# A change to a kernel

A Trainium2 kernel in raw Bass. Each change is traced through the code before it is run; then its result is given, and at the end why.

## The inputs

From the reference program:

~~~python
D_MODEL = 2048
BATCH = 1
SEQ = 512
DEPTH = 1
DEC_BATCH = 1
DEC_SEQ = 32
PAST_LEN = 128
CHUNK = 64
LEFT_CHUNKS = 8
WINDOW = LEFT_CHUNKS * CHUNK
BAND = (LEFT_CHUNKS + 1) * CHUNK
HEAD_DIM = 128
D_A = D_MODEL // 2
N_HEADS_A = D_A // HEAD_DIM
D_M = D_MODEL // 4
N_HEADS_M = D_M // HEAD_DIM
N_MEM = 256
D_RNN = D_MODEL // 4
N_RNN_BLOCKS = 8
RNN_BLOCK = D_RNN // N_RNN_BLOCKS
CONV_B = 4
LRU_C = 8.0
D_FF = 3 * D_MODEL
CONV_F = 3
REL_CLIP = 256
EPS = 1e-6
D_MIX = D_A + D_M + D_RNN
D_IN = 3 * D_A + D_M + 2 * D_RNN
SPLITS = (D_A, 2 * D_A, 3 * D_A, 3 * D_A + D_M, 3 * D_A + D_M + D_RNN)
NEG = -1e30
kernel_name = 'hybrid_stream_chunk_encoder'
~~~

The reference program's inputs, by name, type and shape:

~~~text
x_prompt: float32 [1, 512, 2048]
x_sample: float32 [1, 32, 2048]
cache_a_k: float32 [1, 1, 128, 8, 128]
cache_a_v: float32 [1, 1, 128, 8, 128]
cache_mem_k: float32 [1, 1, 256, 4, 128]
cache_mem_v: float32 [1, 1, 256, 4, 128]
cache_b_conv: float32 [1, 1, 3, 512]
state_b_h: float32 [1, 1, 512]
cache_f_conv: float32 [1, 1, 2, 12288]
mem_prompt: float32 [1, 256, 2048]
g_attn: float32 [1, 2048]
w_in: float32 [1, 2048, 4608]
g_q_a: float32 [1, 128]
g_k_a: float32 [1, 128]
rel_table: float32 [1, 8, 513]
g_q_m: float32 [1, 128]
g_k_m: float32 [1, 128]
g_mem: float32 [1, 2048]
w_mem_kv: float32 [1, 2048, 1024]
conv_b_w: float32 [1, 4, 512]
conv_b_b: float32 [1, 512]
w_rg_a: float32 [1, 8, 64, 64]
b_rg_a: float32 [1, 512]
w_rg_i: float32 [1, 8, 64, 64]
b_rg_i: float32 [1, 512]
lru_lambda: float32 [1, 512]
w_out: float32 [1, 2048, 2048]
g_ffn: float32 [1, 2048]
w_up: float32 [1, 2048, 12288]
conv_f_w: float32 [1, 3, 12288]
conv_f_b: float32 [1, 12288]
w_down: float32 [1, 6144, 2048]
~~~

## The kernel

This version passes the check below. Parts that the changes do not touch are left out, as marked.

~~~python
from contextlib import ExitStack
import concourse.bass as bass
from concourse import mybir
ALU = mybir.AluOpType
ACT = mybir.ActivationFunctionType
F32 = mybir.dt.float32
F32R = mybir.dt.float32r
P = 128
D = 2048
KT = D // P
SEQ, DEC = 512, 32
ROWS = SEQ + DEC
HALF = ROWS // 2
BODY = SEQ - HALF
N_MEM = 256
HA, HM = 8, 4
D_A, D_M, D_RNN = HA * P, HM * P, 512
RT = D_RNN // P
PAST = 128
# ... lines 20 to 34 left out
Q_TILES = SEQ // P
TILES = Q_TILES + 1
# ... lines 37 to 90 left out
def encoder(nc, xT, memT, cache_kT, cache_v, cache_mkT, cache_mv, params, rel_table, w_in,
            w_mem_kv, w_rg_a, w_rg_i, w_out, w_up, w_down,
            yT, kT_out, vT_out, mkT_out, mvT_out, b_conv_out, b_h_out, f_conv_out):
    with ExitStack() as ctx:
        def sb(name, shape, dt=F32):
            return ctx.enter_context(nc.sbuf_tensor(name, shape, dt))
        def sem(name):
            return ctx.enter_context(nc.semaphore(name))
        up_w = ROWS + 2 * (CF - 1)
        UP_W = up_w + DEC
# ... lines 101 to 104 left out
        rows = sb("rows", [P, KT, ROWS])
# ... lines 106 to 115 left out
        rstd = sb("rstd", [P, 2, HALF])
        eps = sb("eps", [P, 1])
        zero = sb("zero", [P, 1])
        mean_rows = sb("mean_rows", [P, P])
        f_last = sb("f_last", [P, 2 * FT, 4])
        overlay = nc.sbuf_base
        def place(cursor, name, shape, dt=F32):
            size = 4
            for n in shape[1:]:
                size *= n
            t = nc.alloc_sbuf_tensor_at(name, shape, dt, offset=overlay + cursor[0])
            cursor[0] += -(-size // 32) * 32
            return t
        at_a = [0]
        ident = place(at_a, "ident", [P, P])
        mean_head = place(at_a, "mean_head", [P, P], F32R)
        z = place(at_a, "z", [P, 2, HALF])
        behind_z = list(at_a)
        sq_high = place(at_a, "sq_high", [P, 2, HALF], F32R)
        sq_low = place(at_a, "sq_low", [P, 2, HALF], F32R)
        sq, sd = place(behind_z, "sq", [P, 2, HALF]), place(behind_z, "sd", [P, 2, HALF])
        vT = place(at_a, "vT", [P, ROWS])
        memk = place(at_a, "memk", [P, HM, N_MEM])
        v_low_at = overlay + at_a[0]
        memv = place(at_a, "memv", [P, HM, 2, P])
# ... lines 141 to 148 stand in the diff
        prob.append(place(at_a, "prob_s", [P, N_MEM]))
        bias = place(at_a, "bias", [P, 2, SEQ])
        assert overlay + at_a[0] >= mem_x_at + 4 * KT * N_MEM
        past = place(at_a, "past", [P, 2, 4, P])
        prob_low_at = overlay + at_a[0]
        rg = place(at_a, "rg", [P, 2, RT, P])
        xb = place(at_a, "xb", [P, ROWS + 2 * (CB - 1)])
        scale_q = place(at_a, "scale_q", [P, 2])
        lam = place(at_a, "lam", [P, 7, RT])
        row_max = place(at_a, "row_max", [P, TILES])
        row_neg = place(at_a, "row_neg", [P, TILES])
        row_sum = place(at_a, "row_sum", [P, TILES])
        row_inv = place(at_a, "row_inv", [P, TILES])
        b_last = place(at_a, "b_last", [P, RT, 2 * (CB - 1)])
        h_last = place(at_a, "h_last", [P, RT, 2])
        assert overlay + at_a[0] <= nc.sbuf_top, (at_a, nc.sbuf_top - overlay)
        def over(name, shape, offset, dt=F32):
            return nc.alloc_sbuf_tensor_at(name, shape, dt, offset=offset)
        v_high = over("v_high", [P, Q_TILES, P], v_rows_at, F32R)
        v_turned = over("v_turned", [P, Q_TILES, P], v_low_at)
        v_low = over("v_low", [P, Q_TILES, P], v_low_at, F32R)
        prob_high = over("prob_high", [P, 10 * P], probT_at_a, F32R)
        prob_turned = over("prob_turned", [P, 10 * P], prob_low_at)
        prob_low = over("prob_low", [P, 10 * P], prob_low_at, F32R)
        assert 4 * 10 * P <= 4 * (2 * RT * P + ROWS + 2 * (CB - 1))
        form = K8 * HALF * 4
        assert overlay + 6 * form <= nc.sbuf_top, nc.sbuf_top - overlay
        b_forms = over("b_forms", [P, 3, 2, K8, HALF], overlay, F32R)
        bh, bl = b_forms[:, :, 0], b_forms[:, :, 1]
        s1_first = over("s1_first", [P, K8 * P], overlay + 5 * form)
        sum1 = over("sum1", [P, ROWS], overlay + 5 * form + 4 * K8 * P)
        sq1 = over("sq1", [P, ROWS], overlay + 5 * form + 4 * K8 * P + 4 * ROWS)
        t3h, t3l, t2h, t2l, t1h, t1l, t4h, t4l = (
            over(f"t{n}", [P, K8, HALF], x_at + n * form, F32R) for n in range(8))
        quarter = [over("pair0", [P, 4, K8 * P], raw_at), over("pair1", [P, 4, K8 * P], rows_at)]
        ring_h = over("ring_h", [P, 3, K8 * P], wh_at, F32R)
        ring_l = over("ring_l", [P, 3, K8 * P], wl_at, F32R)
        s1_buf = over("s1_buf", [P, K8 * P], wh_at + 12 * K8 * P)
        kept_a, kept_b, kept_c = (over(f"kept_{n}", [P, HALF], wl_at + 12 * K8 * P + 4 * HALF * c)
                                  for c, n in enumerate("abc"))
        u_at = rows_at + 16 * K8 * P + 256
        fb = over("fb", [P, 6, HALF], u_at)
        ub = over("ub", [P, 3 * up_w + 2 * cv_w], u_at + 24 * HALF)
        assert u_at + 24 * HALF + 4 * (3 * up_w + 2 * cv_w) <= rows_at + KT * ROWS * 4
        val_at, gate_at = (0, up_w), 2 * up_w
        vbuf = [ub[:, a:a + up_w] for a in val_at]
        gbuf = ub[:, gate_at:gate_at + up_w]
        gate_act = ub[:, 3 * up_w:3 * up_w + cv_w]
        rstd_pad = ub[:, 3 * up_w + cv_w:3 * up_w + 2 * cv_w]
        h_even, h_odd = rstd[:].rearrange("p c n -> p (c n)"), fb[:, 0:2, :].rearrange("p c n -> p (c n)")
        slot_size = 8 * K6 * HALF
        slot_at = [overlay, overlay + slot_size, x_at + 3 * slot_size, x_at + 2 * slot_size, x_at,
                   x_at + slot_size, x_at + 4 * slot_size, overlay + 2 * slot_size,
                   overlay + 3 * slot_size, u_at]
        fh = [over(f"fh{n}", [P, K6, HALF], a, F32R) for n, a in enumerate(slot_at)]
        fl = [over(f"fl{n}", [P, K6, HALF], a + slot_size // 2, F32R) for n, a in enumerate(slot_at)]
        fr = [over(f"fr{n}", [P, K6, HALF], a + slot_size // 2) for n, a in enumerate(slot_at)]
        pair1_d = over("pair1_d", [P, 4, K6 * P], rows_at)
        stage = [over("stage0", [P, 2, ROWS], rows_at + 16 * K6 * P),
                 over("stage1", [P, 2, ROWS], x_at + 5 * slot_size)]
# ... lines 209 to 215 stand in the diff
        first_w = over("first_w", [P, KT, 3, P], raw_at)
        mem_w = [first_w[:, :, n, :] for n in range(3)]
        mem_w += [over(f"mem_w{n + 3}", [P, KT, P], a + 64 * P * half) for n, (a, half) in
                  enumerate(((wh_at, 1), (wh_at, 0), (wh_at, 1), (wl_at, 0), (wl_at, 1)))]
        x_sum = past[:].rearrange("p a c n -> p (a c n)")[:, 0:ROWS]
        x_sq = [xb[:, CB - 1:CB - 1 + ROWS], rg[:].rearrange("p g t n -> p (g t n)")[:, 0:ROWS]]
        spread, table = probT[0:HA, 0:EXT], probT[0:HA, EXT:EXT + 2 * REL + 1]
        slots = [ctx.enter_context(nc.psum_tensor(f"out{n}", [P, 2, 512], F32)) for n in range(4)]
        scores, flip = slots[2][:, 0, :], slots[2][:, 1, :]
        means = slots[3]
        ext_dram = nc.dram_tensor("bias_by_distance", [HA, EXT], F32, kind="Internal")
        b11_dram = nc.dram_tensor("h_b11", [FT // 2, P, HALF], F32, kind="Internal")
        fb_dram = nc.dram_tensor("h_forms", [FT // 2, P, 6, HALF], F32, kind="Internal")
        skew_dram = nc.dram_tensor("bias_skewed", [HA, P, SEQ], F32, kind="Internal")
        raw_loaded = [sem("raw_loaded0"), sem("raw_loaded1")]
        hi_split = sem("hi_split")
        lo_split = sem("lo_split")
        tile_ready = sem("tile_ready")
        tile_read = sem("tile_read")
        xhi = sem("xhi")
        xlo = sem("xlo")
        rows_used = sem("rows_used")
        params_in = sem("params_in")
        conv_f_in = sem("conv_f_in")
# ... lines 240 to 249 left out
        gates_in = sem("gates_in")
        consts = sem("consts")
        set_apart = sem("set_apart")
        pool_step = sem("pool_step")
        dve_step = sem("dve_step")
        act_step = sem("act_step")
        mem_w_in = [sem(f"mem_w_in{n}") for n in range(U_QX)]
        first_x_in = sem("first_x_in")
        first_w_in = [sem(f"first_w_in{n}") for n in range(4)]
        mem_squared = sem("mem_squared")
        mem_scaled = sem("mem_scaled")
        x_squared = sem("x_squared")
        x_summed = sem("x_summed")
        sums_ready = sem("sums_ready")
        prepared = sem("prepared")
        lam_ready = sem("lam_ready")
        lam_exp = sem("lam_exp")
        squares = sem("squares")
        squares_low = sem("squares_low")
        means_ready = sem("means_ready")
        roots_ready = sem("roots_ready")
        normed = sem("normed")
        scores_ready = sem("scores_ready")
        logits_ready = sem("logits_ready")
        exps_ready = sem("exps_ready")
        probs_ready = sem("probs_ready")
        flip_ready = sem("flip_ready")
        flip_read = sem("flip_read")
        turned_high = sem("turned_high")
        turned_low = sem("turned_low")
        k_out = sem("k_out")
        v_out = sem("v_out")
        mk_out = sem("mk_out")
        mv_out = [sem("mv_out0"), sem("mv_out1")]
        xb_ready = sem("xb_ready")
        b_tap = sem("b_tap")
        conv_ready = sem("conv_ready")
        gate_ready = sem("gate_ready")
        gate_open = sem("gate_open")
        decay_ready = sem("decay_ready")
        ratio_ready = sem("ratio_ready")
        scale_ready = sem("scale_ready")
        g_gelu = sem("g_gelu")
        mixed = sem("mixed")
        edges = sem("edges")
        spilled = [sem(f"spilled{n}") for n in range(4)]
        x1_squared = sem("x1_squared")
        sums_x1 = sem("sums_x1")
        x1_scaled = sem("x1_scaled")
        x1_hi = sem("x1_hi")
        x1_lo = sem("x1_lo")
        t1_made = sem("t1_made")
        t2_made = sem("t2_made")
        t3_made = sem("t3_made")
        t4_half = sem("t4_half")
        t4_made = sem("t4_made")
# ... lines 306 to 354 left out
        def keys(a, t):
            if a < HM:
                return N_MEM
            return (t + 1) * P if t < Q_TILES else PAST + DEC
        def probT_at(a, t):
            if a < HM:
                return t * N_MEM
            return t * (t + 1) // 2 * P
        def turned(t):
            at = (0, 3 * P, 5 * P, 6 * P)
            for c in range(0, t + 1, 2):
                n = min(2, t + 1 - c)
                step = at[c + 1] - at[c] if n > 1 else P
                yield flip[:, c * P:(c + n) * P].rearrange("p (b n) -> p b n", n=P), at[c] + t * P, n, step
        def blocks(buf, at, n, step):
            return buf[:, at:at + n * step].rearrange("p (b n) -> p b n", n=step)[:, :, 0:P]
        def key_block(buf, c):
            at = (0, 4 * P, 7 * P, 9 * P)[c]
            return buf[:, at:at + (Q_TILES - c) * P]
        def mem_bank(t):
            if t in (4, 5):
                return (scores, means[:, 1, :])[t - 4][:, 0:N_MEM]
            return slots[t % 2][:, t // 2 % 2, 0:N_MEM]
        def mem_vT(n):
            return (vT[:, 0:N_MEM], vT[:, N_MEM:2 * N_MEM], sq[:, 1, 0:N_MEM], sd[:, 1, 0:N_MEM])[n]
# ... lines 380 to 431 left out
        def _(sp):
# ... lines 433 to 465 left out
            def head_loads(h, hr, flips=0, logits=0):
# ... lines 467 to 471 left out
                sp.dma_start(bias[:, h % 2, :], skew_dram.ap()[hr] if isinstance(hr, int) else
                             skew_dram.ap()[bass.ds(hr, 1)].rearrange("o p n -> (o p) n")
                             ).then_inc(bias_in[h % 2], 16)
                if isinstance(hr, int):
                    keys, values = cache_kT[hr], cache_v[:, hr, :]
                else:
                    keys = cache_kT[bass.ds(hr, 1)].rearrange("o p n -> (o p) n")
                    values = cache_v[:, bass.ds(hr, 1), :]
# ... lines 480 to 484 left out
            def store_k(h, hr, more=0):
                sp.wait_ge(normed, N_HEAD + 2 * h + 2 + 2 * more)
                apart(sp, more)
                store(kT_out, hr, kT[:, :], k_out)
            def store_v(h, hr, more=0):
                sp.wait_ge(tile_read, U_HEAD + PER_H * (h + 1) + PER_H * more)
                apart(sp, more)
                store(vT_out, hr, vT[:, :], v_out)
# ... lines 493 to 549 left out
            def period(h, hr, i=0):
                u, more = U_HEAD + PER_H * h, 2 * PER_H * i
                load(u, in_w(hr * P), more)
                if h >= 1:
                    head_loads(h - 1, hr - 1, 2 * PER_A * i, 2 * TILES * i)
                if h >= 2:
                    store_v(h - 2, hr - 2, 2 * i)
                load(u + 1, in_w(hr * P + D_A), more)
                if h == 0:
                    m_past(HM - 1)
                load(u + 2, in_w(hr * P + 2 * D_A), more)
                if h >= 1:
                    store_k(h - 1, hr - 1, 2 * i)
# ... lines 563 to 736 left out
        def _(pool):
# ... lines 738 to 771 left out
            pool.wait_ge(flip_read, flips_before(HM + HA))
# ... lines 773 to 846 left out
        def _(act):
            def hi(u, more=0, tiles=0):
# ... lines 849 to 852 left out
                nc.scalar.copy(wh[:, u % 2, :], raw[:, u % 2, :]).then_inc(hi_split, 1)
            def split_rows(gain, first, end, ready, at=11, between=None, tiles=range(KT)):
                for k in tiles:
                    ready(k)
                    src, dst = rows[:, k, first:end], xh[:, k, first:end]
                    if gain is None:
                        nc.scalar.copy(dst, src).then_inc(xhi, 1)
# ... lines 860 to 872 left out
                    act.wait_ge(normed, n + more)
                if width == ROWS:
                    dst, src = out[:], means[:, :, 0:HALF]
                else:
                    dst, src = out[:, 0, 0:width], means[:, 0, 0:width]
                nc.scalar.activation(dst, src, ACT.Sqrt, bias=eps[:]).then_inc(roots_ready, 1)
            def exps(a, t, more=0):
                act.wait_ge(logits_ready, TILES * a + t + 1 + TILES * more)
                n, w = (P if t < Q_TILES else DEC), keys(a, t)
                nc.scalar.activation(prob[t][0:n, 0:w], prob[t][0:n, 0:w], ACT.Exp,
                                     bias=row_neg[0:n, t:t + 1],
                                     accum_out=row_sum[0:n, t:t + 1]).then_inc(exps_ready, 1)
            def read_prob(a, t, more=0):
                w = flips_before(a) + (2 if a >= HM else 0) + t
                act.wait_ge(flip_ready, w + 1 + PER_A * more)
                at = probT_at(a, t)
                if t < Q_TILES and a < HM:
                    n = keys(a, t)
                    nc.scalar.copy(probT[:, at:at + n], flip[:, 0:n]).then_inc(flip_read, 1)
                elif t < Q_TILES:
                    for src, *where in turned(t):
                        ins = nc.scalar.copy(blocks(prob_turned, *where), src)
                    ins.then_inc(flip_read, 1)
                    act.wait_ge(flip_read, w + 1 + PER_A * more)
                    for src, *where in turned(t):
# ... lines 898 to 908 stand in the diff
                    nc.scalar.copy(v_turned[:], flip.rearrange("p (t n) -> p t n", n=P)).then_inc(flip_read, 1)
                    act.wait_ge(flip_read, flips_before(HM + h) + 1 + PER_A * more)
                    nc.scalar.copy(v_high[:], v_turned[:]).then_inc(turned_high, 1)
                else:
                    nc.scalar.copy(v_rows[0:DEC, Q_TILES, :], flip[0:DEC, 0:P]).then_inc(flip_read, 1)
            def read_output(a, s, slot, more=0):
                w = flips_before(a + 1) - 2 + s
                act.wait_ge(flip_ready, w + 1 + PER_A * more)
                n, at = (SEQ, 0) if s == 0 else (DEC, SEQ)
                dst = rows[:, slot, at:at + n] if isinstance(slot, int) else \
                    rows[:, bass.ds(slot, 1), at:at + n].rearrange("p o n -> p (o n)")
                nc.scalar.copy(dst, flip[:, 0:n]).then_inc(flip_read, 1)
            def memory_head(m, beat):
                if beat == 8:
                    read_output(m, 1, HA + m)
                if beat == 7:
                    read_output(m, 0, HA + m)
                if 2 <= beat < 2 + TILES:
                    read_prob(m, beat - 2)
                if beat < TILES:
                    exps(m, beat)
            def band_head(h, hr, beat, i=0):
                a = HM + h
                if beat in (1, 2):
# ... lines 933 to 940 stand in the diff
                if (beat == 2) != last:
                    return
                if beat == 0:
                    act.wait_ge(xb_ready, j + 1)
                    w, b = col("conv_b_w", (CB - 1) * RT + j), col("conv_b_b", j)
                    chain.link(nc.scalar.activation(xc[:, 0:SEQ], xb[:, CB - 1:CB - 1 + SEQ],
                                                    ACT.Identity, bias=b, scale=w))
                    at = SEQ + 2 * (CB - 1)
                    nc.scalar.activation(xc[:, SEQ:ROWS], xb[:, at:at + DEC], ACT.Identity,
                                         bias=b, scale=w).then_inc(b_tap, 1)
                if beat in (2, 3):
                    n = beat - 2
                    act.wait_ge(gate_ready, 2 * j + n + 1)
                    nc.scalar.activation(halves((ga, gi)[n]), means[:, :, 0:HALF], ACT.Sigmoid,
                                         bias=col(("b_rg_a", "b_rg_i")[n], j)).then_inc(gate_open, 1)
                if beat == 4:
                    act.wait_ge(lam_ready, 1)
                    act.wait_ge(gate_open, 2 * j + 1)
                    chain.link(nc.scalar.activation(dec, ga, ACT.Exp, scale=lam[:, 6, j:j + 1]))
                    nc.scalar.activation(tan, ga, ACT.Tanh, scale=lam[:, 0, j:j + 1]
                                         ).then_inc(decay_ready, 1)
                if beat == 5:
                    act.wait_ge(ratio_ready, j + 1)
                    nc.scalar.activation(tan, tan, ACT.Sqrt, bias=zero[:]).then_inc(scale_ready, 1)
            def head_norm(beat, h, q_or_k, i=0):
                n = N_HEAD + 2 * h + q_or_k
                if beat == 0:
                    square(n, U_HEAD + PER_H * h + q_or_k, 4 * i, 2 * PER_H * i)
                else:
                    root(n, 4 * i)
# ... lines 971 to 981 left out
            def read_mem_v(n):
                act.wait_ge(flip_ready, n + 1)
                nc.scalar.copy(memv[:, n], flip[:, 0:N_MEM].rearrange("p (c n) -> p c n", c=2)
                               ).then_inc(flip_read, 1)
# ... lines 986 to 993 left out
            root(N_MEMROWS, width=N_MEM)
            for u in range(3, U_QX):
                heads = [n for what, n in mem_steps(u) if what == "k"]
                for n in heads:
                    square(N_MEMK + n, n, width=N_MEM)
# ... lines 999 to 1003 left out
                for n in heads:
                    root(N_MEMK + n, width=N_MEM)
# ... lines 1006 to 1034 left out
                    if beat == 5:
                        root(N_QM + m)
                        if m >= 1:
                            recurrence(m - 1, beat)
            for beat in range(12):
                if beat in (4, 8):
                    head_norm(0, 0, beat // 4 - 1)
                if beat in (0, 5, 8):
                    hi(U_HEAD + 1 + beat // 4)
                if beat == 0:
                    memory_head(HM - 2, 8)
                if beat < 9:
                    if beat != 5:
                        recurrence(HM - 1, beat)
                    memory_head(HM - 1, beat)
                    recurrence(HM - 1, beat, True)
                    if beat == 5:
                        head_norm(1, 0, 0)
                        recurrence(HM - 1, beat)
                if beat == 9:
                    head_norm(1, 0, 1)
            def period(h, hr, i=0):
                u, more = U_HEAD + PER_H * h, 2 * PER_H * i
                for beat in range(12):
                    if beat in (4, 8):
# ... lines 1060 to 1068 stand in the diff
                period(2, 2 * i + 2, i)
                period(3, 2 * i + 3, i)
                chain.leave(3)
            def gelu_gate(j):
                act.wait_ge(tile_read, U_GB + j + 1)
                nc.scalar.activation(z[:], z[:], ACT.Gelu_apprx_tanh).then_inc(g_gelu, 1)
            for beat in range(12):
                if beat % 4 == 0:
                    hi(U_GB + 1 + beat // 4)
                band_head(HA - 1, HA - 1, beat)
                if beat in (7, 11):
                    gelu_gate(beat // 4 - 1)
            hi(U_OUT)
            gelu_gate(2)
            def o_ready(k):
                if k == 0:
                    act.wait_ge(rows_used, 1)
                    act.wait_ge(flip_read, flips_before(HM + HA))
                if k == KT // 2:
                    act.wait_ge(tile_ready, U_OUT)
                    gelu_gate(3)
                if k >= HA + HM:
                    act.wait_ge(mixed, k - HA - HM + 1)
            split_rows(None, 0, ROWS, o_ready, 11, lambda: hi(U_OUT + 1))
            def hi_x1(k):
# ... lines 1094 to 1107 left out
            def hi_t(dst, src):
                nc.scalar.copy(dst, src).then_inc(t_hi, 1)
            def hi_op(p, i):
# ... lines 1111 to 1127 left out
                nc.scalar.copy(ring_h[:, n % 3, 0:width(i)], weight_of(p, i)).then_inc(op_hi, 1)
            def keep_a(i):
# ... lines 1130 to 1136 left out
                nc.scalar.copy(kept_a[:], x_bank(i)).then_inc(a_kept, 1)
            def keep_b(i):
# ... lines 1139 to 1141 left out
                nc.scalar.copy(kept_b[:], x_bank(i)).then_inc(b_kept, 1)
            def keep_c(i):
# ... lines 1144 to 1146 left out
                nc.scalar.copy(kept_c[:], x_bank(i)).then_inc(c_kept, 1)
            def past_f(i):
# ... lines 1149 to 1155 left out
                for buf, tile in ((vbuf[i % 2], i), (gbuf, FT + i)):
                    n = 2 * tile + PAR["past_f"]
                    ins = nc.scalar.copy(buf[:, SEQ + CF - 1:SEQ + 2 * (CF - 1)], par[:, n:n + 2])
                ins.then_inc(past_f_in, 1)
            def read_c21(i):
# ... lines 1161 to 1167 left out
                nc.scalar.copy(dst, x_bank(i)).then_inc(c21_read, 1)
            def tap_f(i, gate):
# ... lines 1170 to 1178 left out
                lasts = ub[:, n:n + 2 * (DEC + CF - 1)].rearrange("p (c n) -> p c n", c=2)[:, :, 0:CF - 1]
                nc.scalar.copy(f_last[:, tile, :].rearrange("p (c n) -> p c n", c=2), lasts
# ... lines 1181 to 1245 left out
            def hi_form(g, step):
# ... lines 1247 to 1250 left out
                nc.scalar.copy(fh[n % SLOTS_D][:], fr[n % SLOTS_D][:]).then_inc(form_hi, 1)
# ... lines 1252 to 1289 left out
        def _(dve):
# ... lines 1291 to 1359 left out
            def logits(a, t, more=0):
                n, w = (P if t < Q_TILES else DEC), keys(a, t)
# ... lines 1362 to 1367 left out
                else:
# ... lines 1369 to 1371 left out
                    first = SEQ - w if t < Q_TILES else Q_TILES * P - PAST - P
                    add = bias[0:n, h % 2, first:first + w]
                apart(dve, more)
                link(nc.vector.tensor_tensor_reduce(
                    out=prob[t][0:n, 0:w], in0=scores[0:n, 0:w], in1=add, scale=1.0, scalar=-3e38,
# ... lines 1377 to 1379 left out
            def probs(a, t, more=0):
                n, w = (P if t < Q_TILES else DEC), keys(a, t)
                dve.wait_ge(exps_ready, TILES * a + t + 1 + TILES * more)
                link(nc.vector.reciprocal(row_inv[0:n, t:t + 1], row_sum[0:n, t:t + 1]))
                nc.vector.tensor_scalar(prob[t][0:n, 0:w], prob[t][0:n, 0:w], row_inv[0:n, t:t + 1],
# ... lines 1385 to 1395 left out
            def head(a, beat, more=0):
# ... lines 1397 to 1402 left out
                if a >= HM and 4 <= beat < 4 + Q_TILES:
                    low_prob(a - HM, beat - 4, more)
            def recurrence(j, beat):
                def tap(k):
                    return col("conv_b_w", k * RT + j)
                if beat == 0:
# ... lines 1409 to 1416 left out
                    nc.vector.tensor_tensor(xb[:, at:at + DEC], src[:, 1, BODY:HALF],
# ... lines 1418 to 1422 left out
                    nc.vector.tensor_copy(b_last[:, j, CB - 1:], xb[:, at + DEC - CB + 1:at + DEC]
                                          ).then_inc(xb_ready, 1)
                if beat == 1:
                    dve.wait_ge(b_tap, j + 1)
                    dve.wait_ge(xb_ready, j + 1)
                    for k in range(CB - 2, -1, -1):
# ... lines 1429 to 1431 left out
                        ins = nc.vector.scalar_tensor_tensor(xc[:, SEQ:ROWS], xb[:, at:at + DEC],
# ... lines 1433 to 1477 left out
                link(v.tensor_scalar(L[3], L[3], 1.0 / n, None, ALU.add))
            link(v.tensor_tensor(L[3], L[3], L[4], ALU.mult))
            link(v.scalar_tensor_tensor(L[3], L[3], 2.0, L[2], ALU.mult, ALU.add))
            v.tensor_scalar(L[6], L[3], -8.0, None, ALU.mult)
            v.tensor_scalar(L[0], L[3], 8.0, None, ALU.mult).then_inc(lam_ready, 1)
            dve.wait_ge(table_in, 16)
            flat = Q_TILES * P - 1 - REL
            v.tensor_copy(spread[:, 0:flat], table[:, 2 * REL:2 * REL + 1].to_broadcast([HA, flat]))
            v.tensor_copy(spread[:, flat:EXT], table[:, 2 * REL:2 * REL - (EXT - flat):-1]
                          ).then_inc(spread_ready, 1)
            split_rows(0, "g_attn", 0, ROWS, tiles=x_tiles(2))
            row_factor(N_MEMROWS, sd, N_MEM)
            for u in range(3, U_QX - 1):
                for what, n in mem_steps(u):
                    if what == "k":
                        read_z(n, N_MEMK + n, width=N_MEM)
                    else:
                        read_v(HM + n, n, width=N_MEM)
                split_rows(0, "g_attn", 0, ROWS, tiles=x_tiles(u))
                for what, n in mem_steps(u):
                    if what == "k":
                        normalise(N_MEMK + n, memk[:, n, :], col("g_k_m"), width=N_MEM)
            for what, n in mem_steps(U_QX - 1):
                read_v(HM + n, n, width=N_MEM)
# ... lines 1502 to 1507 stand in the diff
                if m >= 1:
                    for beat in range(4):
                        recurrence(m - 1, beat)
                        if beat == 0:
                            lo(u + 1)
                        head(m - 1, beat)
                if m == 0:
                    row_factor(N_XROWS, sd)
                read_z(u, N_QM + m)
                square_low(u, m)
                if m == 0:
                    lo(u + 2)
                for beat in range(4, 8):
                    if beat == 6:
                        normalise(N_QM + m, q_m[m % 2], scale_q[:, 1:2])
                    if m >= 1:
                        recurrence(m - 1, beat)
                        head(m - 1, beat)
                        if beat == 5:
                            lo(u + 2)
            def period(h, i=0):
                u, more, a = U_HEAD + PER_H * h, 2 * PER_H * i, HM + h - 1
                for beat in range(12):
                    if beat in (4, 8):
# ... lines 1532 to 1540 left out
                    if beat == 6:
                        dve.wait_ge(scores_ready, TILES * (a + 1) + 2 * TILES * i)
                        normalise(N_HEAD + 2 * h, qT[:, :], scale_q[:, 0:1], 4 * i)
                    if beat == 10:
                        if h >= 1:
                            dve.wait_ge(k_out, 16 * h + 32 * i)
                        normalise(N_HEAD + 2 * h + 1, kT[:, :], col("g_k_a"), 4 * i)
# ... lines 1548 to 1586 left out
            def add_mix(m, mm, more=0):
                t = U_OUT + m
                dve.wait_ge(tile_ready, t + 1 + more)
                if isinstance(mm, int):
                    x = halves(rows[:, mm, :])
                else:
                    x = rows[:, bass.ds(mm, 1), :].rearrange("p o (c n) -> p (o c) n", c=2)
# ... lines 1594 to 1890 left out
        def _(pe):
            mm = nc.tensor.matmul
            def products(out, weights, high, low, first, last):
                w_high, w_low = weights
                for c, (dst, hs, ls) in enumerate(zip(out, high, low)):
                    mm(dst, w_high, hs, start=first, stop=False)
                    mm(dst, w_high, ls, start=False, stop=False)
                for c, (dst, hs) in enumerate(zip(out, high)):
                    ins = mm(dst, w_low, hs, start=False, stop=last)
                return ins
            def mem_quarter(u, n):
                for k in range(4 * n, 4 * n + 4):
                    if u == 0:
                        pe.wait_ge(mem_scaled, k + 1)
                    ins = mm(mem_bank(u), mem_w[u][:, k, :], mem_x[:, k, :],
# ... lines 1906 to 1936 left out
            def mean(n, matrix, square, more=0, width=ROWS):
                if n > 0:
                    pe.wait_ge(roots_ready, n + more)
                if width < ROWS:
                    mm(means[:, 0, 0:width], matrix, square[:, 0:width],
                       start=True, stop=True).then_inc(means_ready, 1)
                    return
                for c in range(2):
                    ins = mm(means[:, c, 0:HALF], matrix, square[:, c * HALF:(c + 1) * HALF],
                             start=True, stop=True)
                ins.then_inc(means_ready, 1)
            def flat(ap):
                return ap.rearrange("p c n -> p (c n)")
            def mem_mean(m):
                pe.wait_ge(squares, m + 1)
                mean(N_MEMK + m, mean_head[:].bitcast(F32), sq[:, 0, :], width=N_MEM)
            def head_mean(n, count, more=0):
                pe.wait_ge(squares_low, count + more)
                pe.wait_ge(roots_ready, n + more)
                for c in range(2):
                    mm(means[:, c, 0:HALF], mean_head[:], sq_high[:, c, :], start=True, stop=False)
                    ins = mm(means[:, c, 0:HALF], mean_head[:], sq_low[:, c, :], start=False, stop=True)
                ins.then_inc(means_ready, 1)
            def score(a, t, more=0):
                if a or t:
                    pe.wait_ge(logits_ready, TILES * a + t + TILES * more)
                s = a % 2
                if t == 0:
                    n = N_QM + a + 1 if a < HM else N_HEAD + 2 * (a - HM) + 2
                    pe.wait_ge(normed, n + 2 * more)
# ... lines 1967 to 1981 stand in the diff
                if w:
                    pe.wait_ge(flip_read, w + more)
            def turn(dst, src):
                n = src.shape[0]
                return nc.tensor.transpose(dst, src, ident[0:n, 0:n])
            def flip_prob(a, t, more=0):
                w = flips_before(a) + (2 if a >= HM else 0) + t
                pe.wait_ge(probs_ready, TILES * a + t + 1 + TILES * more)
                flip_free(w, PER_A * more)
                if t < Q_TILES:
                    for c in range(keys(a, t) // P):
# ... lines 1993 to 2001 stand in the diff
                flip_free(m)
                for c in range(2):
                    ins = turn(flip[:, c * P:(c + 1) * P], mem_vT(m)[:, c * P:(c + 1) * P])
                ins.then_inc(flip_ready, 1)
            def flip_v(h, s, more=0):
                pe.wait_ge(tile_read, U_HEAD + PER_H * (h + 1) + PER_H * more)
                flip_free(flips_before(HM + h) + s, PER_A * more)
                if s == 0:
                    for t in range(Q_TILES):
                        ins = turn(flip[:, t * P:(t + 1) * P], vT[:, t * P:(t + 1) * P])
                else:
                    ins = turn(flip[0:DEC, 0:P], vT[:, SEQ:ROWS])
                ins.then_inc(flip_ready, 1)
            def output(a, s, more=0):
                flip_free(flips_before(a + 1) - 2 + s, PER_A * more)
                if s == 0:
                    if a < HM:
                        for t in range(Q_TILES):
                            n = keys(a, t) // P
                            for c in range(n):
                                at = probT_at(a, t) + c * P
                                ins = mm(flip[:, t * P:(t + 1) * P], memv[:, a, c, :], probT[:, at:at + P],
                                         start=c == 0, stop=c == n - 1)
                    else:
                        pe.wait_ge(turned_low, TILES * (a - HM + 1) + TILES * more)
                        for c in range(Q_TILES):
                            out, high, low = flip[:, c * P:SEQ], key_block(prob_high, c), key_block(prob_low, c)
                            mm(out, v_high[:, c, :], high, start=c == 0, stop=False, skip_group_check=True)
                            mm(out, v_high[:, c, :], low, start=False, stop=False, skip_group_check=True)
                            ins = mm(out, v_low[:, c, :], high, start=False, stop=c == Q_TILES - 1,
                                     skip_group_check=True)
                else:
                    at = probT_at(a, Q_TILES)
                    mm(flip[:, 0:DEC], past[:, a % 2, 2, :], probT[:, at:at + DEC], start=True, stop=False)
                    if a < HM:
# ... lines 2037 to 2044 stand in the diff
                    score(m, beat)
                if 2 <= beat < 2 + TILES:
                    flip_prob(m, beat - 2)
                if beat == 7:
                    output(m, 0)
            def band_head(h, beat, i=0):
                a, more = HM + h, 2 * i
                if beat < TILES:
                    score(a, beat, more)
                if beat in (1, 2):
# ... lines 2055 to 2062 stand in the diff
                pe.wait_ge(conv_ready, j + 1)
                pe.wait_ge(roots_ready, N_QM + j + 1)
                if j or n:
                    pe.wait_ge(gate_open, 2 * j + n)
                for c in range(2):
                    ins = mm(means[:, c, 0:HALF], rg[:, n, j, :], xc[:, c * HALF:(c + 1) * HALF],
                             start=True, stop=True)
                ins.then_inc(gate_ready, 1)
            pe.wait_ge(consts, 1)
            for n in range(WARM):
                mm(means[:, 0, 0:P], mean_rows[:], mean_rows[:], start=True, stop=True)
            pe.wait_ge(consts, 6)
            def mem_between(u):
                def between(beat):
                    for n, (what, m) in enumerate(mem_steps(u)):
                        if beat != (2, 3)[n]:
                            continue
                        if what == "k":
                            mem_mean(m)
                        else:
                            flip_memory(m)
                return between
            for n in range(4):
                if n:
                    pe.wait_ge(first_w_in[n], 16)
# ... lines 2088 to 2092 left out
            mean(N_MEMROWS, mean_rows[:], mem_sum, width=N_MEM)
            for u in range(3, U_QX):
                mem_unit(u, mem_between(u))
            for m in range(HM):
                u = U_QX + 2 * m
                def q_between(beat, m=m):
# ... lines 2099 to 2105 left out
                    if beat == 0 and m >= 2:
                        output(m - 2, 1)
# ... lines 2108 to 2119 left out
            def head_unit(h, n, i=0):
                def between(beat):
                    b = 4 * n + beat
                    if h == 0:
                        if b == 0:
                            output(HM - 2, 1)
                        if b < 8:
                            memory_head(HM - 1, b)
                        if b == 8:
                            output(HM - 1, 1)
# ... lines 2130 to 2151 left out
            def last_units():
# ... lines 2153 to 2157 left out
                for u in (U_END - 2, U_END - 1):
                    pe.wait_ge(hi_split, u - U_QX + 1)
                    pe.wait_ge(tile_read, u - 1)
                    for k in range(KT):
                        for c, (a, b) in enumerate(cols):
                            ins = mm(bank(u, c), weight(wh, u, k), xl[:, k, a:b], start=k == 0, stop=False)
                        if u == U_END - 1 and k in (K8 - 1, KT - 1):
                            ins.then_inc(rows_used, 1)
                for u in (U_END - 2, U_END - 1):
                    pe.wait_ge(lo_split, u - U_QX + 1)
                    for k in range(KT):
                        for w in (wh, wl):
                            for c, (a, b) in enumerate(cols):
                                ins = mm(bank(u, c), weight(w, u, k), xh[:, k, a:b], start=False,
# ... lines 2172 to 2176 left out
            pe.wait_ge(flip_read, flips_before(HM + HA))
            def multiply(p, i):
# ... lines 2179 to 2207 left out
                for k in range(tiles):
                    w_high, w_low = (t[:, n % 3, k * P:(k + 1) * P] for t in (ring_h, ring_l))
                    mm(out, w_high, high[:, k, :], start=opens and k == 0, stop=False, skip_group_check=True)
                    mm(out, w_high, low[:, k, :], start=False, stop=False, skip_group_check=True)
                    ins = mm(out, w_low, high[:, k, :], start=False, stop=k == tiles - 1, skip_group_check=True)
# ... lines 2213 to 2232 left out
_OUTS = [("yT", (D, ROWS)), ("kT", (HA, P, ROWS)), ("vT", (HA, P, ROWS)), ("mkT", (HM, P, N_MEM)),
         ("mvT", (HM, P, N_MEM)), ("b_conv", (P, RT, 2 * (CB - 1))), ("b_h", (P, RT, 2)),
# ... lines 2235 to 2290 left out
~~~

## The check

Each version is built for the chip and then run in the instruction-level simulator with its race detector on. The run must end, and the outputs must be finite and agree with the reference within bounds. A version can fail by a data race, a semaphore race, a deadlock, NaN or inf, wrong values, a read of memory that it has not written, or a refusal by the build. The simulator fills memory that was never written with NaN and refuses most reads of bytes that still belong to an earlier tile.

## Change 1, to the kernel above

~~~diff
--- before.py
+++ after.py
@@ -141,8 +141,9 @@
         probT_at_a = overlay + at_a[0]
         probT = place(at_a, "probT", [P, 10 * P + 2 * DEC])
         mem_x_at = overlay + at_a[0]
-        qT = place(at_a, "qT", [P, ROWS])
-        kT = place(at_a, "kT", [P, ROWS])
+        qT_at = overlay + at_a[0]
+        q_and_k = place(at_a, "q_and_k", [P, 2 * ROWS])
+        qT, kT, q_wide = q_and_k[:, 0:ROWS], q_and_k[:, ROWS:], q_and_k[:, SEQ:SEQ + P]
         v_rows_at = overlay + at_a[0]
         v_rows = place(at_a, "v_rows", [P, TILES, P])
         prob = [place(at_a, f"prob{t}", [P, max(t + 1, 2) * P]) for t in range(Q_TILES)]
@@ -209,7 +210,8 @@
         y_rest = over("y_rest", [P, 2, ROWS], u_at + slot_size)
         assert u_at + slot_size + 8 * ROWS <= rows_at + KT * ROWS * 4 and 5 * slot_size + 8 * ROWS <= 8 * form
         xc, ga, gi, dec, tan = (rows[:, n, :] for n in range(5))
-        q_m = [rows[:, 5, :], rows[:, 6, :]]
+        q_m = [rows[:, 5, :], rows[:, 7, :]]
+        q_m_wide = [rows[:].rearrange("p k n -> p (k n)")[:, n * ROWS + SEQ:n * ROWS + SEQ + P] for n in (5, 7)]
         mem_x = over("mem_x", [P, KT, N_MEM], mem_x_at)
         mem_sq = over("mem_sq", [P, KT, N_MEM], wl_at)
         mem_sum = z[:, 1, 0:N_MEM]
@@ -898,11 +900,13 @@
                         ins = nc.scalar.copy(blocks(prob_high, *where), blocks(prob_turned, *where))
                     ins.then_inc(turned_high, 1)
                 elif a < HM:
-                    nc.scalar.copy(probT[:, at:at + 2 * DEC], flip[:, 0:2 * DEC]).then_inc(flip_read, 1)
+                    nc.scalar.copy(probT[:, at:at + 2 * DEC].rearrange("p (b n) -> p b n", n=DEC),
+                                   flip[:, 0:2 * P].rearrange("p (b n) -> p b n", n=P)[:, :, 0:DEC]
+                                   ).then_inc(flip_read, 1)
                 else:
                     chain.link(nc.scalar.copy(probT[:, at:at + DEC], flip[:, 0:DEC]))
                     nc.scalar.copy(probT[0:DEC, at + DEC:at + 2 * DEC],
-                                   flip[0:DEC, DEC:2 * DEC]).then_inc(flip_read, 1)
+                                   flip[0:DEC, P:P + DEC]).then_inc(flip_read, 1)
             def read_v(h, s, more=0):
                 act.wait_ge(flip_ready, flips_before(HM + h) + s + 1 + PER_A * more)
                 if s == 0:
@@ -933,8 +937,8 @@
                     read_v(h, beat - 1, 2 * i)
                 if 3 <= beat < 3 + TILES:
                     read_prob(a, beat - 3, 2 * i)
-                if beat in (8, 9):
-                    read_output(a, beat - 8, hr, 2 * i)
+                if beat in (9, 10):
+                    read_output(a, beat - 9, hr, 2 * i)
                 if beat < TILES:
                     exps(a, beat, 2 * i)
             def recurrence(j, beat, last=False):
@@ -1060,9 +1064,11 @@
                         head_norm(0, h, beat // 4 - 1, i)
                     if beat % 4 == 0:
                         hi(u + 1 + beat // 4, more, more)
+                    if beat == 9:
+                        head_norm(1, h, 1, i)
                     band_head(h - 1, hr - 1, beat, i)
-                    if beat in (5, 9):
-                        head_norm(1, h, beat // 4 - 1, i)
+                    if beat == 5:
+                        head_norm(1, h, 0, i)
             period(1, 1)
             with act.Fori(0, 3) as i:
                 chain.enter(i, 2)
@@ -1502,6 +1508,9 @@
             lo(U_QX)
             split_rows(0, "g_attn", 0, ROWS, tiles=x_tiles(U_QX - 1))
             read_v(U_QX - 1, HM - 1, width=N_MEM)
+            v.memset(prob[Q_TILES][:], 0.0)
+            v.memset(v_rows[:, Q_TILES, :], 0.0)
+            v.memset(probT[:, 10 * P + DEC:10 * P + 2 * DEC], 0.0)
             lo(U_QX + 1)
             for m in range(HM):
                 u = U_QX + 2 * m
@@ -1967,15 +1976,16 @@
                 if t == Q_TILES:
                     pe.wait_ge(past_in[s], 32 * (a // 2 + 1) + 16 * more)
                 q = q_m[s] if a < HM else qT[:, :]
+                q_decode = q_m_wide[s] if a < HM else q_wide
                 cached = flat(past[:, s, 0:2, :])
                 if t < Q_TILES:
                     key = memk[:, a, :] if a < HM else kT[:, 0:keys(a, t)]
                     ins = mm(scores[:, 0:keys(a, t)], q[:, t * P:(t + 1) * P], key, start=True, stop=True)
                 elif a < HM:
-                    ins = mm(scores[0:DEC, 0:N_MEM], q[:, SEQ:ROWS], cached, start=True, stop=True)
-                else:
-                    mm(scores[0:DEC, 0:PAST], q[:, SEQ:ROWS], cached[:, 0:PAST], start=True, stop=True)
-                    ins = mm(scores[0:DEC, PAST:PAST + DEC], q[:, SEQ:ROWS], kT[:, SEQ:ROWS],
+                    ins = mm(scores[:, 0:N_MEM], q_decode, cached, start=True, stop=True)
+                else:
+                    mm(scores[:, 0:PAST], q_decode, cached[:, 0:PAST], start=True, stop=True)
+                    ins = mm(scores[:, PAST:PAST + DEC], q_decode, kT[:, SEQ:ROWS],
                              start=True, stop=True)
                 ins.then_inc(scores_ready, 1)
             def flip_free(w, more=0):
@@ -1993,9 +2003,8 @@
                         ins = turn(flip[:, c * P:(c + 1) * P], prob[t][:, c * P:(c + 1) * P])
                 else:
                     apart(pe, more)
-                    turn(flip[:, 0:DEC], prob[t][0:DEC, 0:P])
-                    n = P if a < HM else DEC
-                    ins = turn(flip[0:n, DEC:2 * DEC], prob[t][0:DEC, P:P + n])
+                    turn(flip[:, 0:P], prob[t][:, 0:P])
+                    ins = turn(flip[:, P:2 * P], prob[t][:, P:2 * P])
                 ins.then_inc(flip_ready, 1)
             def flip_memory(m):
                 pe.wait_ge(tile_read, HM + m + 1)
@@ -2037,8 +2046,8 @@
                         ins = mm(flip[:, 0:DEC], past[:, a % 2, 3, :], probT[:, at + DEC:at + 2 * DEC],
                                  start=False, stop=True)
                     else:
-                        ins = mm(flip[:, 0:DEC], v_rows[0:DEC, Q_TILES, :],
-                                 probT[0:DEC, at + DEC:at + 2 * DEC], start=False, stop=True)
+                        ins = mm(flip[:, 0:DEC], v_rows[:, Q_TILES, :],
+                                 probT[:, at + DEC:at + 2 * DEC], start=False, stop=True)
                 ins.then_inc(flip_ready, 1)
             def memory_head(m, beat):
                 if beat < TILES:
@@ -2055,8 +2064,8 @@
                     flip_v(h, beat - 1, more)
                 if 3 <= beat < 3 + TILES:
                     flip_prob(a, beat - 3, more)
-                if beat in (8, 9):
-                    output(a, beat - 8, more)
+                if beat in (9, 10):
+                    output(a, beat - 9, more)
             def gate(j, n):
                 if j == 0 and n == 0:
                     pe.wait_ge(gates_in, 16 * 4)
~~~

### Trace

1. Hunks in order.
 - `q_and_k` replaces `qT` and `kT`. `q_wide` is columns 512 to 640.
 - `q_m[1]` moves from rows 6 to rows 7. `q_m_wide` covers 128 columns from 512 of rows 5 and 7.
 - ACT `read_prob` for t=4 reads `flip` blocks at stride P.
 - ACT band `read_output` moves from beats 8, 9 to 9, 10.
 - ACT `head_norm(1, h, 1)` now precedes `band_head` at beat 9.
 - DVE gets three memsets: `prob[4]`, `v_rows[:, 4]`, `probT[:, 1312:1344]`.
 - PE decode scores write 128 partitions of `scores`.
 - PE decode flips become two full 128x128 transposes.
 - PE band decode output contracts over 128 partitions.
 - PE band `output` moves to beats 9, 10.

2. Space. One row tile is 544*4 = 2176 bytes, which is 68*32, so the old pair took 4352 bytes and `q_and_k` takes 4352. `v_rows_at` and every later offset stay where they were. `qT` and `kT` are now access patterns. The printed uses are `qT[:, :]`, `kT[:, 0:keys(a, t)]` and `kT[:, SEQ:ROWS]`, all of which slice such a pattern. `q_wide` takes qT columns 512 to 543 and kT columns 0 to 95, all inside the tensor and on partition dim 0.

3. Can `q_wide` race with the kT write? `score(a, 4)` follows `score(a, 0)`, whose `normed` wait is `N_HEAD + 2*(a-HM) + 2`, so both q and k of this head are finished. The next k write is at beat 10 on DVE, behind the beat 6 wait `scores_ready, TILES * (a + 1)`, which covers all five scores of the previous head. The q write stands behind the same wait. Closed in both directions.

4. `q_m_wide[0]` reads rows 6, columns 0 to 95. Who writes them? They hold x, already consumed by `split_rows`. Rows 6 is no longer a q buffer, so `normalise` of head 1 or 3 cannot write under this read. The next visible writer is `read_output` of band head 6, long after memory head 2. The extra outputs fall on `scores` partitions 32 to 127, and `logits` reads `scores[0:n]` with n=32.

5. `q_m_wide[1]` reads rows 8, columns 0 to 95, and ACT writes rows 8 in `read_output(0, 0, HA + 0)`. Is PE ordered after it at `score(1, 4)`? At beat 2 of memory head 1 PE runs `flip_prob(1, 0)` with `flip_free(flips_before(1))`. The two outputs of head 0 are numbers `flips_before(1) - 2` and `- 1`, so that `flip_read` wait covers both reads. Beat 4 comes later on PE. For head 3, rows 8 has long been stable. Heads 1, 2 and 3 write rows 9, 10 and 11. The data are finite in every case.

6. Rows 7 as `q_m[1]`: the scratch names take rows 0 to 4, and printed output slots for memory heads start at 8. Band head 7 writes rows 7 at the very end. Whether an omitted recurrence line uses rows 7 is not visible.

7. Memset targets. From `mem_x_at`: q and k 4352, `v_rows` 2560 to 6912, `prob0` to `prob3` 1024+1024+1536+2048 to 12544, `prob[4]` 12544 to 13568. `mem_x` spans 16384 bytes, so `prob[4]` and `v_rows[:, 4]` (6400 to 6912) lie inside it. Does PE still read `mem_x`? The memsets follow `read_v(U_QX - 1, HM - 1, width=N_MEM)`, which consumes the last memory unit's bank, and the Trainium skill's TensorE page says matmuls start and complete in program order. So all `mem_x` reads are finished. The wait inside `read_v` on DVE is omitted, but its read of that finished bank needs one.

8. `probT` memset: columns 1312 to 1343. Band t=4 has `at` = 4*5/2*128 = 1280, so `at + DEC` = 1312 matches exactly. `prob_high` ends at 1280. Memory t=4 uses 1024 to 1087. `flat` is 255 and the table has 513 columns. With EXT near 640 the table ends near 1153, clear of 1312. Partitions 32 to 127 therefore stay zero. ACT writes only `probT[0:DEC, ...]` there.

9. `v_rows[:, 4]`: `v_high` covers four tiles, 2048 bytes, and stops before tile 4. ACT `read_v` writes only `v_rows[0:DEC, Q_TILES, :]`. In the wider matmul, partitions 32 to 127 are zero times zero, never NaN. The memset reaches ACT and PE through later DVE increments such as `probs_ready`; VectorE's queue is strict FIFO, and every such consumer waits on DVE instructions far behind the memsets.

10. `prob[4]` decode flip. Partitions 32 to 127 hold zero from the memset, and `logits`, `exps` and `probs` touch only `0:n`, n=32. For a band head w = 128+32 = 160, so columns 160 to 255 of partitions 0 to 31 keep memory head 3's finite values. Could they reach an output? They land in `flip[32:128, P:P+DEC]`, and ACT takes `flip[0:DEC, P:P + DEC]` only. For memory heads, `flip[:, 0:256]` viewed as (2, 128) and cut to 32 gives [P, 2, 32], equal to the destination 64 columns as (2, 32). Block 1, column c is prob row c, keys 128 to 255, as `past[:, a % 2, 3, :]` expects.

11. Decode scores in PSUM: the band pair opens two disjoint column ranges, each with `start=True, stop=True`. The second clears the bank's bits but no data, and nothing accumulates on the first range, so both survive. Output is 256 or 160 columns, within one bank. Stationary operand is 128x128 fp32.

12. Beat shift. Flip numbering: v flips beats 1, 2, probability flips 3 to 7, outputs 9, 10. PE and ACT agree, and number order is unchanged. Loops run 12 beats, so 10 fits, including `band_head(HA - 1, HA - 1, beat)`. Next period's first flip is at beat 1, so `v_high`, `v_low` and `v_rows` are not refilled before ACT's `flip_ready` wait, which follows the outputs on PE.

13. Deadlock at beat 9? ACT now runs `root` first, waiting for PE's k mean, then `read_output(a, 0)`. PE beat 9 `output(a, 0)` needs `flip_read` through beat 7's `read_prob`, already passed by ACT. PE beat 10 `output(a, 1)` needs `read_output(a, 0)`, hence the root, hence the k mean. A cycle needs PE to issue the k mean after its beat 10 output. The PE lines placing the mean are left out; DVE normalises k at beat 10 and q at beat 6, with the q root at beat 5, pairing the k mean with beat 9. On either side of `band_head` at beat 9 no cycle forms.

14. Past slots: `output(a, 1)` reads `past[:, a % 2, 2]` one beat later. `head_loads` takes flip counts, not beats, though its wait is omitted. `chain.link` counts per ACT period are unchanged by the reorder.

15. Weighing. No visible fault. The riskiest new access is PE's read of rows 8 beside ACT's output write, closed by `flip_free(flips_before(1))` in `flip_prob(1, 0)`. Remaining risk is the unseen mean position and any hidden use of rows 7. The forecast is that the version should pass.

Verdict before the run: it passes the check (chance of passing: 84 in 100).

### Result

The version passed the check. It also gave the right result on a Trainium2 chip.

## Why change 1 passed

A near version read memory that it had not written, or went out of bounds:

~~~text
RuntimeError: Attempt to read data for sbuf tensor q_wide_142 (id: 111) accessed memory that's potentially conflicting with
  - qT_60 (line 126, 
~~~

From that version to this one:

~~~diff
--- before.py
+++ after.py
@@ -143,6 +143,6 @@
         mem_x_at = overlay + at_a[0]
         qT_at = overlay + at_a[0]
-        qT = place(at_a, "qT", [P, ROWS])
-        kT = place(at_a, "kT", [P, ROWS])
+        q_and_k = place(at_a, "q_and_k", [P, 2 * ROWS])
+        qT, kT, q_wide = q_and_k[:, 0:ROWS], q_and_k[:, ROWS:], q_and_k[:, SEQ:SEQ + P]
         v_rows_at = overlay + at_a[0]
         v_rows = place(at_a, "v_rows", [P, TILES, P])
@@ -213,5 +213,4 @@
         q_m = [rows[:, 5, :], rows[:, 7, :]]
         q_m_wide = [rows[:].rearrange("p k n -> p (k n)")[:, n * ROWS + SEQ:n * ROWS + SEQ + P] for n in (5, 7)]
-        q_wide = over("q_wide", [P, SEQ + P], qT_at)[:, SEQ:]
         mem_x = over("mem_x", [P, KT, N_MEM], mem_x_at)
         mem_sq = over("mem_sq", [P, KT, N_MEM], wl_at)
@@ -279,5 +278,4 @@
         flip_ready = sem("flip_ready")
         flip_read = sem("flip_read")
-        decode_cleared = sem("decode_cleared")
         turned_high = sem("turned_high")
         turned_low = sem("turned_low")
@@ -1513,5 +1511,5 @@
             v.memset(prob[Q_TILES][:], 0.0)
             v.memset(v_rows[:, Q_TILES, :], 0.0)
-            v.memset(probT[:, 10 * P + DEC:10 * P + 2 * DEC], 0.0).then_inc(decode_cleared, 1)
+            v.memset(probT[:, 10 * P + DEC:10 * P + 2 * DEC], 0.0)
             lo(U_QX + 1)
             for m in range(HM):
@@ -2006,6 +2004,4 @@
                 else:
                     apart(pe, more)
-                    if a == 0:
-                        pe.wait_ge(decode_cleared, 1)
                     turn(flip[:, 0:P], prob[t][:, 0:P])
                     ins = turn(flip[:, P:2 * P], prob[t][:, P:2 * P])
~~~

The easiest place to break was the decode stationary operand of band heads. It needs 128 columns from column 512: 32 of the q row and 96 of the k row beside it. The line that keeps it right is `qT, kT, q_wide = q_and_k[:, 0:ROWS], q_and_k[:, ROWS:], q_and_k[:, SEQ:SEQ + P]`. Every write of q and k, and the wide read, goes through one tensor, and 640 is below 1088.

The near version placed `qT` and `kT` separately and read the same bytes through `over("q_wide", [P, SEQ + P], qT_at)[:, SEQ:]`, a tensor nothing wrote. Its message names the read of `q_wide_142` as conflicting with `qT_60`. The rule, from the message and the check's text, is that for most reads bytes written under one tensor may not be read under another name that never wrote them. The near version also carried `decode_cleared`, which is absent here, and this version still passes. That wait was therefore not needed for the check.

`q_m_wide` obeys the rule too, as it is a view of `rows`. Order is held by `normed` before the scores and by DVE's `scores_ready, TILES * (a + 1)` wait before q and k are rewritten. The zero memsets write `prob[Q_TILES]`, `v_rows` and `probT` under the names PE reads.

The trace in hindsight. No step's conclusion is found false, but step 2's list of printed uses is incomplete: `store_k` and DVE's `normalise` also take `kT[:, :]`, which slices the pattern just as well. Step 2 decided it: `q_wide` takes "qT columns 512 to 543 and kT columns 0 to 95, all inside the tensor", 32 + 96 = 128. It stopped at bounds, though, and never said that one shared tensor name is what makes the read legal; step 15 ranked the rows 8 read as riskiest instead. Steps 3, 5, 7 and 10 recount correctly.

Step 8 guessed EXT "near 640"; step 13 rested on the left-out placement of the k mean; steps 6 and 14 rested on left-out recurrence and `head_loads` lines; step 7 on a left-out wait in DVE's `read_v`. The pass settles those doubts for the simulator, and the correct chip run shows no hang or wrong result there.

To carry over. When an operand is widened across two adjacent buffers, check that the wide read goes through the same tensor that wrote all its bytes; most reads through an overlaid tensor that nothing writes are refused by the simulator even if the addresses and values are right.
